# A change to a kernel

A Trainium2 kernel in Tile for eight cores. Each change is traced through the code before it is run; then its result is given, and at the end why.

## The inputs

From the reference program:

~~~python
D_MODEL = 1024
BATCH = 1
SEQ = 512
DEPTH = 2
N_HEADS_A = 8
HEAD_DIM_A = 64
WIDTH_A = N_HEADS_A * HEAD_DIM_A
DILATED_PATTERNS = ((128, 1), (512, 4), (2048, 16))
N_POOL_GROUPS = 4
POOL_WINDOWS = (2, 4, 8, 16)
WIDTH_B = D_MODEL // 2
POOL_GROUP_DIM = WIDTH_B // N_POOL_GROUPS
MIX_WIDTH_EVEN = WIDTH_A + WIDTH_B
IN_WIDTH_EVEN = 3 * WIDTH_A + WIDTH_B
REL_BUCKETS = 32
REL_MAX_DISTANCE = 2048
N_HEADS_C = 4
INNER_C = 2 * D_MODEL
HEAD_DIM_C = INNER_C // N_HEADS_C
CONV_WIDTH = 4
QKV_BLOCK = 4
MLSTM_CHUNK = 64
D_FF = 256 * ((8 * D_MODEL // 3 + 255) // 256)
FFN_RESIDUAL = 0.5
RMS_EPS = 1e-6
N_EVEN = (DEPTH + 1) // 2
N_ODD = DEPTH // 2
kernel_name = 'hybrid_dilated_pool_mlstm_macaron'
~~~

The reference program's inputs, by name, type and shape, before any split over the cores:

~~~text
x: bfloat16 [1, 512, 1024]
rel_bias: bfloat16 [32, 8]
norm_gains: bfloat16 [2, 3, 1024]
ffn_w_gate: bfloat16 [2, 2, 1024, 2816]
ffn_w_up: bfloat16 [2, 2, 1024, 2816]
ffn_w_down: bfloat16 [2, 2, 2816, 1024]
ev_w_in: bfloat16 [1, 1024, 2048]
ev_q_gain: bfloat16 [1, 64]
ev_k_gain: bfloat16 [1, 64]
ev_pool_w: bfloat16 [1, 4, 128, 128]
ev_pool_scale: bfloat16 [1, 512]
ev_w_out: bfloat16 [1, 1024, 1024]
od_w_in: bfloat16 [1, 1024, 4096]
od_conv_w: bfloat16 [1, 4, 2048]
od_conv_b: bfloat16 [1, 2048]
od_wq: bfloat16 [1, 512, 4, 4]
od_wk: bfloat16 [1, 512, 4, 4]
od_wv: bfloat16 [1, 512, 4, 4]
od_w_gates: bfloat16 [1, 6144, 8]
od_b_gates: bfloat16 [1, 8]
od_skip: bfloat16 [1, 2048]
od_out_gain: bfloat16 [1, 2048]
od_w_out: bfloat16 [1, 2048, 1024]
~~~

## The kernel

This version passes the check below. Parts that the changes do not touch are left out, as marked.

~~~python
import math
import numpy as np
import ml_dtypes
import concourse.bass as bass
from concourse import mybir
BF = mybir.dt.bfloat16
F32 = mybir.dt.float32
ACT = mybir.ActivationFunctionType
ALU = mybir.AluOpType
AX = mybir.AxisListType
S, D, P = 512, 1024, 128
DFF_L = 352
MT = [(0, 128), (128, 128), (256, 96)]
CH = 256
NCH = S // CH
EPS = 1e-6
ALL = ("core_a", "core_b", "hbm")
NEG = -30000.0
def input_shard_spec():
    return {
        "ffn_w_gate": (None, None, None, ALL),
        "ffn_w_up": (None, None, None, ALL),
        "ffn_w_down": (None, None, ALL, None),
        "od_w_out": (None, ALL, None),
    }
def _bucket(d):
    max_exact = 16
    df = np.maximum(d.astype(np.float32), np.float32(1.0))
    large = max_exact + (
        np.log(df / np.float32(max_exact)).astype(np.float32)
        / np.float32(math.log(2048 / max_exact)) * np.float32(16)
    ).astype(np.int32)
    large = np.minimum(large, 31)
    return np.where(d < max_exact, d, large)
# ... lines 35 to 66 left out
    def __init__(self):
        self.eng = dict.fromkeys("VATGSDR", 0.0)
        self.ready = {}
    def of(self, aps):
        return max([self.ready.get(a.tensor.name, 0.0) for a in aps], default=0.0)
    def send(self, dst, src):
        start = max(self.eng["G"], self.of([src])) + 0.55
        self.eng["G"] = start
        big = dst.free_size() * mybir.dt.size(dst.dtype) / 4096
        start = max(start, self.eng["R"])
        self.eng["R"] = start + 1.46 * big
        self.ready[dst.tensor.name] = start + 1.46 * big + 0.33
# ... lines 79 to 97 left out
    def __init__(self, e, kind, est):
        self.e, self.kind, self.est = e, kind, est
# ... lines 100 to 130 left out
def kernel(tc, ins, outs):
# ... lines 132 to 139 left out
    with ExitStack() as st:
# ... lines 141 to 150 left out
        drp = st.enter_context(tc.tile_pool(name="dram", bufs=1, space=bass.MemoryType.DRAM))
        def psum(dt=F32, n=512, name="ps"):
            return psp.tile([P, 512] if dt == F32 else [P, 1024], dt, name=name, tag="ps")
        est = _Estimate()
        V, A, T, G, SY = (_Eng(e, k, est) for e, k in (
            (nc.vector, "V"), (nc.scalar, "A"), (nc.tensor, "T"), (nc.gpsimd, "G"), (nc.sync, "S")))
        mm = T.matmul
        EXT = mybir.EngineType
        st.enter_context(tc.manual_schedule(engines={EXT.PE, EXT.Activation, EXT.DVE, EXT.Pool}))
        xn_in = [b2k.tile([P, D], BF, name=f"xin{t}", tag="b2k") for t in range(4)]
        eyeb = cp.tile([P, P], BF, name="eyeb")
        ngr = cp.tile([48, P], BF, name="ngr")
        eyef_t = cp.tile([P, P], F32, name="eyef")
        f32c = cp.tile([P, 256 + 128 + 32], F32, name="f32c")
# ... lines 165 to 170 left out
        def ld_x(t, q):
            q.dma_start(out=xn_in[t][:], in_=ins["x"][0][t * P:(t + 1) * P, :])
        wg, wu, wd = {}, {}, {}
        def gate(t):
            G.memset(t, 0.0)
        def ffn_tiles(l, j):
            wg[l, j] = wp.tile([P, 8, DFF_L], BF, name=f"wg{l}{j}", tag=f"wg{(2 * l + j) % 3}")
            wu[l, j] = wp.tile([P, 8, DFF_L], BF, name=f"wu{l}{j}", tag=f"wu{(2 * l + j) % 3}")
            wd[l, j] = wp.tile([P, 3, D], BF, name=f"wd{l}{j}", tag=f"wd{(2 * l + j) % 3}")
        def ld_g(l, j):
            SY.dma_start(out=wg[l, j][:], in_=ins["ffn_w_gate"][l, j].rearrange("(k p) f -> p k f", p=P))
        def ld_u(l, j):
            SY.dma_start(out=wu[l, j][:], in_=ins["ffn_w_up"][l, j].rearrange("(k p) f -> p k f", p=P))
        def ld_d(l, j):
            dv = ins["ffn_w_down"][l, j]
            SY.dma_start(out=wd[l, j][:, 0:2, :], in_=dv[0:256, :].rearrange("(m p) d -> p m d", p=P))
            SY.dma_start(out=wd[l, j][0:96, 2, :], in_=dv[256:352, :])
# ... lines 188 to 193 left out
        onesb = cp.tile([P, P], BF, name="onesb")
        V.memset(onesb[:], 1.0)
        warm = pwm.tile([P, 512], F32, name="warm")
# ... lines 197 to 206 left out
        xsl = cp.tile([P, 4, P], BF, name="xsl")
        SY.dma_start(out=xsl[:], in_=ins["x"][0][:, bass.ds(pid * 128, 128)].rearrange("(t p) d -> p t d", p=P))
        evr = cp.tile([8, P], BF, name="evr")
# ... lines 210 to 215 left out
        rb = cp.tile([32, 8], BF, name="rb")
        SY.dma_start(out=rb[:], in_=ins["rel_bias"][:, :])
        oh = b2k.tile([34, 640], BF, name="oh", tag="b2k")
        SY.dma_start(out=oh[:], in_=oh_d[:, :])
        pw = cp.tile([64, P], BF, name="pw")
        SY.dma_start(out=pw[:], in_=ins["ev_pool_w"][0].rearrange("g c d -> (g c) d")[bass.ds(pid * 64, 64), :])
        evw = wp.tile([P, 8, 4, 64], BF, name="evw")
        evsrc = ins["ev_w_in"][0].rearrange("(k p) c -> p k c", p=P)
        evo = wp.tile([P, D], BF, name="evo")
        evo2 = b2k.tile([P, D], BF, name="evo2", tag="b2k")
        SY.dma_start(out=evo2[:], in_=ins["ev_w_out"][0][bass.ds(hn * 128 + 512, 128), :])
        band = cp.tile([P, 3, P], BF, name="band")
        odr = cp.tile([112, P], BF, name="odr")
        bgrep = cp.tile([P, 8], BF, name="bgrep")
        wxm = wp.tile([P, 8, 512], BF, name="wxm")
        wz = wp.tile([P, 8, 256], BF, name="wz")
        odsrc = ins["od_w_in"][0].rearrange("(k p) c -> p k c", p=P)
        wo = wp.tile([P, 2, D], BF, name="wo")
        bdw = cp.tile([P, 3, 4, 4], BF, name="bdw")
        wgt = cp.tile([P, 3, 2, 8], BF, name="wgt")
        def pieces():
            for j in range(4):
                def f(j=j):
                    if j == 0:
                        gate(evw[0:1, 0, :, 0:1])
                    SY.dma_start(out=evw[:, :, j, :], in_=evsrc[:, :, bass.ds(pid * 64 + j * 512, 64)])
                yield f
            def f():
                gate(evo[0:1, 0:1])
                gate(band[0:1, 0, 0:1])
                SY.dma_start(out=evo[0:64, :], in_=ins["ev_w_out"][0][bass.ds(pid * 64, 64), :])
                SY.dma_start(out=band[:], in_=band_d[bass.ds(hn, 1)].rearrange("o b p t -> p (o b) t"))
# ... lines 248 to 253 left out
                        def f(t=t, src=src, k=k):
                            gate(t[0:1, k, 0:1])
                            SY.dma_start(out=t[:, k:k + 2, :], in_=src[:, k:k + 2, :])
# ... lines 257 to 259 left out
                    def f(m=m, o=o, n=n):
                        gate(wd[l, j][0:1, m, 0:1])
                        SY.dma_start(out=wd[l, j][0:n, m, :], in_=dv[o:o + n, :])
# ... lines 263 to 268 left out
                    def f(t=t, off=off, mul=mul, k=k):
                        gate(t[0:1, k, 0:1])
                        SY.dma_start(out=t[:, k:k + 4, :], in_=odsrc[:, k:k + 4, bass.ds(off * 256 + mul, 256)])
                    yield f
            for a in range(2):
                def f(a=a):
                    gate(wo[0:1, a, 0:1])
                    SY.dma_start(out=wo[:, a, :], in_=ins["od_w_out"][0][a * P:(a + 1) * P, :])
# ... lines 277 to 293 left out
        ones1 = cp.tile([P, 1], F32, name="ones1")
        V.memset(ones1[:], 1.0)
        mhalf = cp.tile([P, 2], F32, name="mhalf")
        V.memset(mhalf[:], -0.5)
        euler = cp.tile([P, 2], F32, name="euler")
        V.memset(euler[:], math.e)
        xs = sp.tile([P, S], F32, name="xs")
        rx = [[[sp.tile([P, 8, P], BF, name=f"rx{s}{c}{h}") for h in range(2)] for c in range(NCH)] for s in range(2)]
        ag = [[sp.tile([P, 8, CH], BF, name=f"ag{s}{c}") for c in range(NCH)] for s in range(2)]
        ssr = [[sp.tile([P, 8, 2], F32, name=f"ssr{s}{c}") for c in range(NCH)] for s in range(2)]
        gr = [sp.tile([P, 8, 4], F32, name=f"gr{c}") for c in range(NCH)]
        q2 = sp.tile([P, S], BF, name="q2")
        k2h = sp.tile([P, S], BF, name="k2h")
        k1l = sp.tile([64, S], BF, name="k1l")
        vz = sp.tile([P, 4, P], BF, name="vz")
        uz = sp.tile([P, 4, P], BF, name="uz")
        G.memset(vz[:], 0.0)
        G.memset(uz[:], 0.0)
        xm = sp.tile([P, 4, S + 4], BF, name="xm")
        xc = sp.tile([P, 4, S], BF, name="xc")
        vv = sp.tile([P, 4, 512], BF, name="vv")
        gcol = sp.tile([P, 4], F32, name="gcol")
        for a in range(4):
            G.memset(xm[:, a, 0:3], 0.0)
        def evac(i, o, i_):
            if i % 2 == 0:
                V.tensor_copy(o, i_)
            else:
                A.copy(o, i_)
        coln = cp.tile([P, 48], F32, name="coln")
        gown = cp.tile([P, 6], F32, name="gown")
        cole = cp.tile([P, 8], F32, name="cole")
        colo = cp.tile([P, 112], F32, name="colo")
        cols = cp.tile([P, 32], F32, name="cols")
        psc = cp.tile([P, 1], F32, name="psc")
        gqk = cp.tile([P, 1], F32, name="gqk")
        Tb = cp.tile([P, 512], BF, name="Tb")
        lo = cp.tile([34, P], BF, name="lo")
        pwT = cp.tile([P, P], BF, name="pwT")
        frd = drp.tile([P * 640], BF, name="frd")
        def prep0():
            pt = psum(BF)
            T.transpose(pt[:, 0:48], ngr[:], eyeb[0:48, 0:48])
            V.tensor_copy(coln[:], pt[:, 0:48])
        def prep_a():
            V.tensor_copy(gown[:], coln[:].rearrange("p (n k) -> p n k", k=8)[:, :, bass.ds(pid, 1)].rearrange("p n k -> p (n k)"))
            pt2 = psum(BF)
            for t in range(4):
                T.transpose(pt2[:, t * P:(t + 1) * P], xsl[:, t, :], eyeb[:])
            A.copy(xs[:], pt2[:, 0:512])
        def prep_b():
# ... lines 345 to 352 left out
            fr = b2k.tile([P, 640], BF, name="fr", tag="b2k")
# ... lines 354 to 359 left out
        def prep_b2():
            pt = psum(BF)
            T.transpose(pt[:, 0:64], pw[:], eyeb[0:64, 0:64])
            V.memset(pwT[:], 0.0)
            V.tensor_scalar(pwT[:, 64:128], pt[:, 0:64], psc[:, 0:1], None, ALU.mult)
            yield when(pwT[:], evo2[:])
            for h in range(2):
                ps = psum()
                mm(ps[:], lhsT=pwT[:], rhs=evo2[:, h * 512:(h + 1) * 512], start=True, stop=True)
                evac(h, evo[64:128, h * 512:(h + 1) * 512], ps[64:128, :])
        bd = cp.tile([P, 3, 4, P], BF, name="bd")
        bdT = cp.tile([P, 3, 4, P], BF, name="bdT")
        aqk = cp.tile([P, 4, P], BF, name="aqk")
        dg = cp.tile([P, 4, 4, P], BF, name="dg")
        gcx = cp.tile([P, 2, 2, 8], BF, name="gcx")
        cbh = cp.tile([P, 4], F32, name="cbh")
        sk = cp.tile([P, 4], F32, name="sk")
        bgc = cp.tile([P, 2], F32, name="bgc")
# ... lines 378 to 392 left out
        def prep_c1(j):
            for a in range(4):
                G.tensor_tensor(
                    bd[:, j, a, :].rearrange("p (g o) -> p g o", o=4),
                    bdw[:, j, a, :].unsqueeze(1).broadcast_to([P, 32, 4]),
                    m4.unsqueeze(2).broadcast_to([P, 32, 4]), ALU.mult)
                yield ("t", 1.0)
        def prep_c2(a):
            for tap in range(4):
                A.mul(dg[:, a, tap, :], eyeb[:], cols[:, tap * 4 + a: 1 + tap * 4 + a])
                yield ("t", 1.0)
        def prep_c3():
            for j in range(3):
                pt = psum(BF)
                for a in range(4 if j < 2 else 2):
                    T.transpose(pt[:, a * P:(a + 1) * P], bd[:, j, a, :], eyeb[:])
                n = 4 if j < 2 else 2
                evac(j, bdT[:, j, 0:n, :], pt[:, 0:n * P].rearrange("p (a c) -> p a c", a=n))
        def prep_c4():
            ps = psum()
            for a in range(4):
                mm(ps[:, a * P:(a + 1) * P], lhsT=bdT[:, 0, a, :], rhs=bdT[:, 1, a, :], start=True, stop=True)
            V.tensor_scalar(aqk[:].rearrange("p a c -> p (a c)"), ps[:], 0.25 * 512 ** -0.5, None, ALU.mult)
            ps = psum()
            for a in range(2):
                mm(ps[:, a * 8:a * 8 + 8], lhsT=bdT[:, 0, a, :], rhs=wgt[:, 0, a, :], start=True, stop=False)
                mm(ps[:, a * 8:a * 8 + 8], lhsT=bdT[:, 1, a, :], rhs=wgt[:, 1, a, :], start=False, stop=True)
                mm(ps[:, 16 + a * 8:24 + a * 8], lhsT=bdT[:, 2, a, :], rhs=wgt[:, 2, a, :], start=True, stop=True)
            V.tensor_scalar(gcx[:, 0].rearrange("p a o -> p (a o)"), ps[:, 0:16], 0.5, None, ALU.mult)
            V.tensor_copy(gcx[:, 1].rearrange("p a o -> p (a o)"), ps[:, 16:32])
        def halves(t):
            f = t[:].rearrange("p r f -> p (r f)")
            return [f[:, h * 1024:(h + 1) * 1024].rearrange("p (r f) -> p r f", r=8) for h in range(2)]
# ... lines 426 to 429 left out
        MM = 0.132
        xg0 = ag[1]
        def csl(c):
            return slice(c * CH, (c + 1) * CH)
        def when(*aps, urgent=False):
            return ("w", aps, urgent)
        def a2a(dst, src, rep=None):
            est.send(dst, src)
            sem = next(sems)
            if rep:
                inc = cc.remote_dma_broadcast_einops(dst, src, remote_sem=sem, repeat=rep)
            else:
                inc = cc.remote_dma_broadcast_einops(dst, src, remote_sem=sem, rearrange="R p S f -> S p R f")
            cc.wait_inc(sem, inc, acquire=[dst])
        def reduce8(dst, r):
            n = r.shape[-1]
            a1 = b2k.tile([P, 4, n], BF, name="rd1", tag="b2k")
            V.tensor_add(a1[:], r[:, 0:4], r[:, 4:8])
            a2 = b2k.tile([P, 2, n], F32, name="rd2", tag="b2k")
            V.tensor_add(a2[:], a1[:, 0:2], a1[:, 2:4])
            V.tensor_add(dst, a2[:, 0], a2[:, 1])
        def send_half(stage, c, jj, pss):
            po = k2.tile([P, 8, P], BF, name="po")
            for q in range(2):
                evac(q, po[:, q * 4:q * 4 + 4, :], pss[q][:].rearrange("p (a t) -> p a t", a=4))
            a2a(rx[stage % 2][c][jj][:], po[:])
        def exchange(stage, c, rr):
            s = stage % 2
            g = gown[:, stage + 1: stage + 2]
            gxs = t32.tile([P, CH], F32, name="gxs", tag="t32")
            A.mul(gxs[:], xs[:, csl(c)], g)
            if rr is not None:
                rq = t32.tile([P, CH], F32, name="rq", tag="t32")
                A.mul(rq[:], rr[:], 0.25)
                grr = t32.tile([P, CH], F32, name="grr", tag="t32")
                A.mul(grr[:], rq[:], g)
            acc = None
            for jj in range(2):
# ... lines 468 to 470 left out
                xg = k2.tile([P, P], BF, name="xg")
                if stage > 0:
                    a1 = h1k.tile([P, 4, P], BF, name="rd1", tag="h1k")
# ... lines 474 to 495 left out
            sq = k2.tile([P, CH], BF, name="sq")
# ... lines 497 to 501 left out
            ss = k2.tile([P, 2], F32, name="ss")
# ... lines 503 to 505 left out
        def norm_col(stage, c):
            s = (stage - 1) % 2
            me = k4.tile([P, 2], F32, name="me")
            V.tensor_reduce(me[:], ssr[s][c][:].rearrange("p r f -> p f r"), AX.X, ALU.add)
            rc = k4.tile([P, 2], F32, name="rc")
            G.tensor_tensor(rc[:], me[:], mhalf[:], ALU.pow)
            return me, rc
        def rep_rows(rc):
            ps = psum()
            for j in range(2):
                mm(ps[:, j * P:(j + 1) * P], lhsT=rc[:, j:j + 1].broadcast_to([P, P]), rhs=eyef, start=True, stop=True)
            rr = k4.tile([P, CH], F32, name="rr", bufs=3)
            A.copy(rr[:], ps[:, 0:CH])
            return rr
        def first_norm(c):
            ssq = k4.tile([P, 2], F32, name="ssq0")
# ... lines 522 to 537 left out
            for j in range(2):
                junk = b2k.tile([P, D], BF, name="junk", tag="b2k")
                A.activation(junk[:], xn_in[2 * c + j][:], ACT.Square, accum_out=ssq[:, j:j + 1])
            rc = k4.tile([P, 2], F32, name="rc")
# ... lines 542 to 544 left out
        def ffn_h(stage, c, l, j, res):
# ... lines 546 to 551 left out
            h = k2.tile([P, 3, CH], BF, name="h")
# ... lines 553 to 558 left out
            def proj(w, m, dst):
                o, n = MT[m]
                for k in range(8):
                    mm(dst[:n], lhsT=w[:, k, o:o + n], rhs=x[:, k, :], start=k == 0, stop=k == 7)
            def act(m):
                n = MT[m][1]
                gs[m] = t32.tile([P, CH], F32, name="gs", tag="t32")
                V.tensor_mul(gs[m][:n], pg[m][:n], rr[:n])
                th[m] = t32.tile([P, CH], F32, name="th", tag="t32")
                A.activation(th[m][:n], gs[m][:n], ACT.Tanh, scale=0.5)
            def glu(m):
                n = MT[m][1]
                V.scalar_tensor_tensor(th[m][:n], th[m][:n], 1.0, gs[m][:n], ALU.add, ALU.mult)
            def had(m):
                n = MT[m][1]
                V.tensor_mul(h[:n, m, :], th[m][:n], pu[m][:n])
# ... lines 575 to 625 left out
        def down_half(stage, c, jj, w_of):
            pss = []
            for q in range(2):
                ps = psum()
                pss.append(ps)
                for dd in range(4):
                    ops = w_of(q * 4 + dd)
                    for i, (lh, rh) in enumerate(ops):
                        mm(ps[:, dd * P:(dd + 1) * P], lhsT=lh, rhs=rh, start=i == 0, stop=i == len(ops) - 1)
            send_half(stage, c, jj, pss)
        def ffn(stage, c, l, j):
            res = {}
            yield from ffn_h(stage, c, l, j, res)
            h, w = res["h"], wd[l, j]
            yield when(h[:])
            yield from ffn_down(stage, c, h, w, res)
            yield from exchange(stage, c, res["rr"])
        def ev_mixer(stage, c):
            x = ag[(stage - 1) % 2][c]
            mix = [k2.tile([P, P], BF, name=f"mix{j}") for j in range(2)]
            me, rc = norm_col(stage, c)
            em = k4.tile([P, 2], F32, name="em")
            V.tensor_scalar(em[:], me[:], EPS, None, ALU.mult)
            pp, ssq = [], []
            for j in range(2):
# ... lines 651 to 654 left out
                sq = k2.tile([P, 64], F32, name="qsq")
                sv = k4.tile([P, 2], F32, name="ssq")
# ... lines 657 to 664 left out
            for j in range(2):
                i = c * 2 + j
                ps, sv = pp[j], ssq[j]
                qk = k2.tile([P, 4, 64], F32, name="qk")
# ... lines 669 to 687 left out
            for j in range(2):
# ... lines 689 to 695 left out
                mx = k4.tile([P, 1], F32, name="mx")
                V.tensor_reduce(mx[:], pl[:, 0:n], AX.X, ALU.max, negate=True)
                pr = h1k.tile([P, 512], BF, name="pr", tag="h1k")
                rsum = k4.tile([P, 1], F32, name="rsum")
# ... lines 700 to 718 left out
            for j in range(2):
# ... lines 720 to 725 left out
                t_ = h1k.tile([P, 512], BF, name="prT", tag="h1k")
# ... lines 727 to 743 left out
        def od_mixer(stage, c):
# ... lines 745 to 750 left out
            sz = h1k.tile([P, 2, CH], BF, name="sz", tag="h1k")
            def proj(w, a):
                ps = psum()
                for k in range(8):
                    mm(ps[:, 0:CH], lhsT=w[:, k, a * P:(a + 1) * P], rhs=x[:, k, :], start=k == 0, stop=k == 7)
                return ps
            def conv(a):
                pc = psum()
                for tap in range(4):
                    mm(pc[:, 0:CH], lhsT=dg[:, a, tap, :], rhs=xm[:, a, t0 + tap:t0 + tap + CH], start=tap == 0, stop=tap == 3)
                th = t32.tile([P, CH], F32, name="cth", tag="t32")
                A.activation(th[:], pc[:, 0:CH], ACT.Tanh, bias=cbh[:, a:a + 1], scale=0.5)
                u = t32.tile([P, CH], F32, name="cu", tag="t32")
                A.activation(u[:], pc[:, 0:CH], ACT.Identity, bias=cols[:, 16 + a:17 + a])
                return th, u
            def xcf(a, tu):
                V.scalar_tensor_tensor(xc[:, a, t0:t0 + CH], tu[0][:], 1.0, tu[1][:], ALU.add, ALU.mult)
# ... lines 768 to 791 left out
            gsend = k2.tile([P, 8, 4], F32, name="gsend")
# ... lines 793 to 799 left out
            for a in range(2):
                ps = proj(wz, a)
                zs = t32.tile([P, CH], F32, name="zs", tag="t32")
# ... lines 803 to 805 left out
                th = t32.tile([P, CH], F32, name="zth", tag="t32")
# ... lines 807 to 812 left out
            qp = b2k.tile([P, 4, CH], BF, name="qp", tag="b2k")
# ... lines 814 to 821 left out
            ga = k2.tile([P, 4], F32, name="ga")
# ... lines 823 to 826 left out
            ab = k2.tile([P, 2], F32, name="ab")
            V.scalar_tensor_tensor(ab[:], fcol, -1.0, fcol, ALU.mult, ALU.min)
            lf, y1, w1 = (k2.tile([P, 2], F32, name=n) for n in ("lf", "y1", "w1"))
# ... lines 830 to 855 left out
            pf = psum()
            mm(pf[:, 0:256], lhsT=lf[:, 0:1].broadcast_to([P, P]), rhs=trio, start=True, stop=False)
            mm(pf[:, 128:256], lhsT=lf[:, 1:2].broadcast_to([P, P]), rhs=tri, start=False, stop=True)
            pc2 = psum()
            mm(pc2[:, 0:1], lhsT=tri, rhs=lf[:, 0:1], start=True, stop=True)
            mm(pc2[:, 1:2], lhsT=onesf, rhs=lf[:, 0:1], start=True, stop=False)
            mm(pc2[:, 1:2], lhsT=tri, rhs=lf[:, 1:2], start=False, stop=True)
            if c:
                yield (("G", c - 1),)
            F = t32.tile([P, CH], F32, name="Frep", tag="t32")
            gg = gcol[:, 2 * c:2 * c + 2]
            if c == 0:
                V.tensor_copy(F[:], pf[:, 0:CH])
            else:
                car = fprev[c - 1][:, CH - 1:CH]
                V.tensor_scalar(F[:], pf[:, 0:CH], car, None, ALU.add)
            grep = t32.tile([P, CH], F32, name="grep", tag="t32")
            V.tensor_sub(grep[:], pi[:, 0:CH], F[:])
            Gm = t32.tile([P, CH], F32, name="Gm", tag="t32")
            ini = 0.0 if c == 0 else gprev[c - 1][:, CH - 1:CH]
            V.tensor_tensor_scan(Gm[:], grep[:], grep[:], ini, ALU.max, ALU.max)
            V.tensor_sub(gg, icol, pc2[:, 0:2])
            if c:
                V.tensor_scalar(gg, gg, car, None, ALU.subtract)
            fprev[c], gprev[c] = F, Gm
            mark.add(("G", c))
            yield when(Gm[:])
            ns = 2 * c + 2
            W = b2k.tile([P, 4, CH], BF, name="W", tag="b2k")
            Es = []
            for s in range(ns):
                lo_ = 128 if s == ns - 1 else 0
                E = t32.tile([P, CH], F32, name="E", tag="t32")
                jd = s - 2 * c
                if jd < 0:
                    A.activation(E[:], Gm[:], ACT.Exp, bias=gcol[:, s:s + 1], scale=-1.0)
                else:
                    dd = slice(jd * 128, jd * 128 + 128)
                    V.scalar_tensor_tensor(E[:, dd], Gm[:, dd], gcol[:, s:s + 1], mdiag, ALU.subtract, ALU.max)
                    if jd == 0:
                        V.tensor_scalar(E[:, 128:256], Gm[:, 128:256], gcol[:, s:s + 1], None, ALU.subtract)
                    A.activation(E[:, lo_:], E[:, lo_:], ACT.Exp, scale=-1.0)
                ps = psum()
                for a in range(4):
                    mm(ps[:, lo_:CH], lhsT=xc[:, a, s * P:(s + 1) * P], rhs=qp[:, a, lo_:], start=a == 0, stop=a == 3)
                yield when(E[:])
                V.tensor_mul(W[:, s, lo_:], ps[:, lo_:CH], E[:, lo_:])
            yield when(W[:])
            ml = t32.tile([1, CH], F32, name="ml", tag="t32")
            V.tensor_add(ml[:], F[0:1, :], Gm[0:1, :])
            pd = psum()
            for j in range(2):
                mm(pd[:, 4 + j:5 + j], lhsT=ml[0:1, j * P:(j + 1) * P], rhs=ones1[0:1, 0:1], start=True, stop=True)
            for j in range(2):
                n = 2 * c + j + 1
                for s in range(n):
                    mm(pd[:, j:j + 1], lhsT=W[:, s, j * P:(j + 1) * P], rhs=onesb[:, 0:1], start=s == 0, stop=s == n - 1)
            fl = k4.tile([P, 2], F32, name="fl")
            V.tensor_scalar(fl[:], pd[:, 4:6], -1.0, 25.0, ALU.mult, ALU.min)
            A.activation(fl[:], fl[:], ACT.Exp)
            dn = k4.tile([P, 2], F32, name="dn")
            V.tensor_scalar(dn[:], pd[:, 0:2], -1.0, None, ALU.mult)
            V.tensor_max(dn[:], dn[:], pd[:, 0:2])
            V.tensor_max(dn[:], dn[:], fl[:])
            V.scalar_tensor_tensor(dn[:], dn[:], EPS, dn[:], ALU.mult, ALU.mult)
            num = []
            sqs = []
            pre = []
            for a in range(2):
                p1 = t32.tile([P, CH], F32, name="pre", tag="t32")
                V.scalar_tensor_tensor(p1[:], xc[:, a, t0:t0 + CH], sk[:, a:a + 1], sz[:, a, :], ALU.mult, ALU.mult)
                pre.append(p1)
            for a in (0, 1, 2, 3):
                pn = psum()
                for s in range(ns):
                    lo_ = 128 if s == ns - 1 else 0
                    mm(pn[:, lo_:CH], lhsT=vv[:, s, a * P:(a + 1) * P], rhs=W[:, s, lo_:], start=s == 0, stop=s == ns - 1)
                sq = k4.tile([P, CH], BF, name="nsq")
                A.activation(sq[:], pn[:, 0:CH], ACT.Square)
                sqs.append(sq)
                if a < 2:
                    n1 = t32.tile([P, CH], F32, name="n1", tag="t32")
                    V.scalar_tensor_tensor(n1[:], pn[:, 0:CH], sk[:, 2 + a:3 + a], sz[:, a, :], ALU.mult, ALU.mult)
                    num.append(n1)
                yield when()
            yield when(sqs[3][:])
            pss = psum()
            for j in range(2):
                for a in range(4):
                    mm(pss[:, j:j + 1], lhsT=sqs[a][:, j * P:(j + 1) * P], rhs=onesb[:, 0:1], start=a == 0, stop=a == 3)
            V.scalar_tensor_tensor(dn[:], pss[:, 0:2], 1.0 / 512, dn[:], ALU.mult, ALU.add)
            G.tensor_tensor(dn[:], dn[:], mhalf[:], ALU.pow)
            yield when(dn[:])
            dr = rep_rows(dn)
            yield when(dr[:])
            y = [h1k.tile([P, 2, P], BF, name="y", tag="h1k") for _ in range(2)]
            for jj in range(2):
                hs = slice(jj * P, (jj + 1) * P)
                for a in range(2):
                    V.tensor_mul(num[a][:, hs], num[a][:, hs], dr[:, hs])
                    V.tensor_add(y[jj][:, a], num[a][:, hs], pre[a][:, hs])
                yield when(y[jj][:])
                down_half(stage, c, jj, lambda d: [(wo[:, a, d * P:(d + 1) * P], y[jj][:, a]) for a in range(2)])
            yield from exchange(stage, c, None)
        def last_ffn(stage, c, l, j):
            res = {}
            yield from ffn_h(stage, c, l, j, res)
            h, rc = res["h"], res["rc"]
            rq = k4.tile([P, 2], F32, name="rq4")
            V.tensor_scalar(rq[:], rc[:], 0.25, None, ALU.mult)
            pt = psum()
            for jj in range(2):
                T.transpose(pt[:, jj * P:(jj + 1) * P], xs[:, c * CH + jj * P:c * CH + (jj + 1) * P], eyef)
            xst = t32.tile([P, CH], F32, name="xst", tag="t32")
            A.copy(xst[:], pt[:, 0:256])
            w = wd[l, j]
            po = k2.tile([P, 2, 8, P], BF, name="po")
            yield when()
            s = stage % 2
            half = []
            pss = {}
            for jj in range(2):
                for hh in range(2):
                    ps = pss[jj, hh] = psum()
                    for m in range(2):
                        mm(ps[:], lhsT=h[:, m, jj * P:(jj + 1) * P], rhs=w[:, m, hh * 512:(hh + 1) * 512], start=m == 0, stop=False)
                if jj == 0:
                    res["tail"][0]()
            yield when(h[:])
            for jj in range(2):
                for hh in range(2):
                    ps = pss[jj, hh]
                    mm(ps[:], lhsT=h[:96, 2, jj * P:(jj + 1) * P], rhs=w[:96, 2, hh * 512:(hh + 1) * 512], start=False, stop=True)
                    evac(hh, po[:, jj, hh * 4:hh * 4 + 4, :], ps[:].rearrange("p (a d) -> p a d", a=4))
                a2a(rx[s][c][jj][:], po[:, jj])
            yield when(rx[s][c][0][:], urgent=True)
            yo = k2.tile([P, CH], BF, name="yo")
            for jj in range(2):
                sl = slice(jj * P, (jj + 1) * P)
                acc = psum()[:, 0:P]
                for k in range(8):
                    mm(acc, lhsT=eyeb[:], rhs=rx[s][c][jj][:, k, :], start=k == 0, stop=k == 7)
                V.scalar_tensor_tensor(yo[:, sl], acc, rq[:, jj:jj + 1], xst[:, sl], ALU.mult, ALU.add)
                a2a(agl[c][jj], yo[:, sl], "R p f -> S p R f")
                (SY if jj else A).dma_start(out=out[0][c * CH + jj * P:c * CH + (jj + 1) * P, :].rearrange("t (r d) -> t r d", r=8),
                             in_=agl[c][jj])
                yield when(rx[s][c][1][:], urgent=True)
        mark = set()
        prog = {}
        def stream(c):
            prog[c] = -1
            yield when(xn_in[2 * c][:])
            if c == 0:
                prep0()
                mark.add(("p0",))
            else:
                yield (("p0",),)
            prog[c] = 0
            yield from ffn(0, c, 0, 0)
            if c:
                mark.add(("s0",))
            prog[c] = 1
            yield from ev_mixer(1, c)
            prog[c] = 2
            yield from ffn(2, c, 0, 1)
            prog[c] = 3
            yield from ffn(3, c, 1, 0)
            prog[c] = 4
            yield from od_mixer(4, c)
            prog[c] = 5
            yield from last_ffn(5, c, 1, 1)
        def loader():
            yield ("t", 9)
            for n, f in enumerate(pieces()):
                if n >= 16:
                    yield (("s0",),)
                f()
                if n == 15 + 1:
                    mark.add(("small",))
                yield ("t", 0.8 if n < 5 else 1.9)
        def prep():
            yield ("t", 10)
            prep_a()
            yield ("t", 6)
            yield from prep_b()
            yield ("t", 3)
            yield from prep_b2()
            yield (("small",),)
            yield ("t", 8)
            prep_c0()
            yield ("t", 1)
            for j in range(3):
                yield from prep_c1(j)
            prep_c3()
            yield ("t", 2)
            prep_c4()
            yield ("t", 2)
            for a in range(4):
                yield from prep_c2(a)
        streams = [[0.0, loader(), True, -1], [0.0, prep(), True, -2], [0.0, stream(0), False, 0], [0.0, stream(1), False, 1]]
        rank = {-1: -1, 0: 0, 1: -0.5, 2: 2, 3: 3, 4: 4, 5: 5}
        waits = {}
        while streams:
            clock = est.eng["T"]
            run = [e for e in streams if e[3] not in waits or waits[e[3]] in mark]
            last = min((e for e in run if e[3] >= 0), key=lambda e: (rank[prog.get(e[3], 0)], e[3]), default=None)
            ent = min(run, key=lambda e: (max(e[0] - (0.1 if e[2] else 0.9 if e is last else 0.2), clock), not e[2], rank[prog.get(e[3], 0)], e[3]))
            idle = ent[0] - clock
            if idle > 0.5 and clock > 8:
                for _ in range(int((idle - 0.3) / 0.066)):
                    mm(warm[:, 0:P], lhsT=onesb[:], rhs=onesb[:], start=True, stop=True)
            waits.pop(ent[3], None)
            try:
                step = next(ent[1])
            except StopIteration:
                streams.remove(ent)
                continue
            if step[0] == "w":
                ent[0] = est.of(step[1])
                ent[2] = step[2]
            elif step[0] == "t":
                ent[0] = max(ent[0], est.eng["T"]) + step[1]
            else:
                if step[0] not in mark:
                    waits[ent[3]] = step[0]
~~~

## The check

Each version is built for the chip and then run in the instruction-level simulator with its race detector on. The run must end, and the outputs must be finite and agree with the reference within bounds. A version can fail by a data race, a semaphore race, a deadlock, NaN or inf, wrong values, a read of memory that it has not written, or a refusal by the build. The simulator fills memory that was never written with NaN and refuses most reads of bytes that still belong to an earlier tile. Tile gives a tile its slot at its first write; tiles of one tag take their slots in the order in which the code first writes them, while other ready work may be reordered; a deadlock over slots is found when the kernel is built. The race detector takes semaphore waits and drains, with what follows from them, as order. Queue order serves between TensorE's matmuls and transposes, except in the row-tile case below; on another engine it does not order a compute instruction's write after an earlier compute instruction's read, whatever the distance. It also counts as data races, when nothing orders them, two engines on one PSUM bank and 32-partition quadrant, reads included; two matmuls from different row tiles of one tiling mode into one bank and quadrant; and two Pool instructions in which different Q7 cores both read or both write the same 16 partitions, the cores being counted from each operand's start partition. A wait on an engine's compute instruction covers its earlier compute instructions. Most reads of SBUF or PSUM bytes last written under another tensor's name are refused, padding included.

## Change 1, to the kernel above

~~~diff
--- before.py
+++ after.py
@@ -1053,7 +1053,7 @@
             for a in range(4):
                 yield from prep_c2(a)
         streams = [[0.0, loader(), True, -1], [0.0, prep(), True, -2], [0.0, stream(0), False, 0], [0.0, stream(1), False, 1]]
-        rank = {-1: -1, 0: 0, 1: -0.5, 2: 2, 3: 3, 4: 4, 5: 5}
+        rank = {-1: -1, 0: 0, 1: -0.5, 2: 2, 3: 3, 4: 2.5, 5: 2.2}
         waits = {}
         while streams:
             clock = est.eng["T"]
~~~

### Trace

1. The diff has one hunk. `rank` changes its values for progress 4 (from 4 to 2.5) and 5 (from 5 to 2.2). No tile, bank, semaphore, shape or operand changes. The dictionary is read in `last = min(...)` and in the tie-break of `ent = min(run, ...)`, so only the order in which generators emit instructions and the `warm` matmuls put between them can change.

2. Old values favour the stream that lags: stage 3 (3) beat 4 (4), and 4 beat 5. New values reverse this. Stream 0 at stage 4 (2.5) beats stream 1 at stage 3 (3), and stage 5 (2.2) beats 4 (2.5). Stage 2 (2) still beats both. The 0.9 allowance of `e is last` also moves to the leading stream.

3. First trips: until some stream executes `prog[c] = 4`, every key looked up in `rank` is -1, 0, 1, 2 or 3, and their values are all unchanged. Emission is therefore identical up to that point. The estimate and the `warm` matmuls agree too, and the two versions diverge only afterwards.

4. Does every lookup find a key? `prog` takes -1 to 5, and all seven keys remain. The loader and prep entries use `prog.get(e[3], 0)`, giving rank 0. They carry `True` in the urgent place, which precedes rank in the tuple, so neither is newly pushed behind a mixer by rank.

5. Can stream 1 read od_mixer state before stream 0 has written it? For c=1, `ini` is `gprev[0]` and `car` is `fprev[0]`; both come after `yield (("G", c - 1),)`. The mark is added after `fprev[c], gprev[c] = F, Gm`. Stream 1 sits in `waits` until ("G", 0) is in `mark`. The `W` loop for c=1 reads `xc` and `vv` for s=0..3; its reads follow that same gate. The mark does not itself show the `vv` writes, because lines 768 to 791 and 830 to 855 are left out.

6. Could stream 1 overtake at the convolution? For c=1 it reads `xm` from column 256, where columns 256 to 258 belong to chunk 0. At equal rank the index prefers stream 0, and once stream 0 is at 4 or 5 the new ranks favour it further. The change pushes toward writer first.

7. Are stage-5 weights emitted in time? `loader` advances by 1.9 of estimated T time per piece and is urgent. The (1,1) tiles use tag index 3 % 3 = 0, the slot of (0,0), and pieces from n=16 wait for ("s0",), set after stream 1's first FFN, long before stage 4. An earlier stage 5 narrows the distance in time. Part of `pieces` is left out, so the exact last time cannot be formed.

8. Can the order close a slot cycle? `F` and `Gm` of c=0 have tag t32 and are read by c=1 later. Between them and that read, stream 0 writes two `E`, `ml`, two `pre`, two `n1` and then `gxs`; stream 1 writes four `cth`/`cu` pairs and two `zs`/`zth` pairs, then its own `F`, `grep` and `Gm`, with perhaps stage-3 `gs`/`th` and the exchange's `gxs`, `rq` and `grr` before. Engines run in emitted order, so a t32 write that needs F's slot ahead of c=1's read would wait for ever. A longer lead of stream 0 increases this count. The buffer count is in left-out lines 141 to 150.

9. How much longer is the lead? Rank decides only when both adjusted ready times fall below `clock` and urgency is equal; `last` shifts 0.7. Stream 0 stops at `yield when(Gm[:])`, each `E`, `W`, `sqs`, `dn`, `dr` and at its exchange, and stream 1 fills those gaps. The lead grows by part of a stage. This suspicion remains open rather than shown.

10. PSUM and semaphores: `psum()` rotates one tag with dependencies derived from the emitted trace. `a2a` takes `next(sems)` and waits with `acquire=[dst]`, and all eight cores emit the same sequence, since scheduling uses the estimate and not `pid`. Each chunk keeps its own `rx`, `ag` and `ssr`.

11. Weighing: no value, operand or unmarked printed read changes. Races would need a missing dependency, which reordering does not remove. The leading danger is a t32 slot deadlock through `fprev[0]`/`gprev[0]`, possible but unproved; a late weight load ranks behind it. The riskiest access, c=1 reading `fprev[0]`, is ordered by `yield (("G", c - 1),)`. The forecast is a narrow pass.

Verdict before the run: it passes the check (chance of passing: 58 in 100).

### Result

The version passed the check.

## Why change 1 passed

A near version read memory that it had not written, or went out of bounds:

~~~text
concourse.bass_interp.WorkerFailure: Worker process crashed during simulation: 1 (exit code 1), 2 (exit code 1), 3 (exit code 1), 5 (exit code 1), 6 (exit code 1), 7 (exit code 1), 8 (exit code 1)
Worker 1 raised RuntimeError: Attempt to read data for sbuf tensor dg_271 (id: 78) accessed memory that's uninitialized
(The other workers' errors are in this exception's `raised`, and on stderr.)
~~~

From that version to this one:

~~~diff
--- before.py
+++ after.py
@@ -1054,5 +1054,5 @@
                 yield from prep_c2(a)
         streams = [[0.0, loader(), True, -1], [0.0, prep(), True, -2], [0.0, stream(0), False, 0], [0.0, stream(1), False, 1]]
-        rank = {-1: -1, 0: 0, 1: -0.5, 2: -0.6, 3: -0.7, 4: -0.8, 5: -0.9}
+        rank = {-1: -1, 0: 0, 1: -0.5, 2: 2, 3: 3, 4: 2.5, 5: 2.2}
         waits = {}
         while streams:
~~~

The weak place is the `prep` stream. `conv` in `od_mixer` reads `dg[:, a, tap, :]`, which `prep_c2` writes with `A.mul`, and no printed mark orders the two. Only emission order puts the write first, and `rank` helps to choose it.

`prep` starts urgent, but the `when` in `prep_b` already sets `ent[2]` to False, `yield when(pwT[:], evo2[:])` in `prep_b2` does so again, and its later `"t"` steps leave it so. From then on it competes as rank 0. It also waits for `("small",)`, which comes after `("s0",)`, so `prep_c2` is emitted only after stream 1 has finished its first FFN.

Here ranks 2, 3, 2.5 and 2.2 all exceed 0, so `prep` wins every tie against a stream in stages 2 to 5 that is not itself urgent. Until the first `prog[c] = 4` the emission equals that of the passing kernel.

In the near version the differing line gives -0.6 to -0.9. Stages 2 to 5 then win those ties over `prep`, and a `conv` read of `dg` is emitted before its write, so Tile has no write to order it after. The message, `dg_271` uninitialized, fits; `conv` is the only printed reader of `dg`. The deciding rule comes from the code: the tie-break tuple and the cleared urgent flag.

On a chip. No chip run of this version is shown, and a pass in the simulator leaves that open.

The trace in hindsight. The passing forecast rested on steps 5 and 11, which closed c=1's read of `fprev[0]`; the place the near run exposed, `dg`, was never examined.

Step 4 is false: the prep entry does not keep "`True` in the urgent place", because the `when` in `prep_b`, and again the one in `prep_b2`, makes it False. Its rank, 0, then decides ties with streams that are not urgent, and it still wins those against stages 4 and 5 here because 2.5 and 2.2 exceed 0.

Step 11 named `fprev[0]` as riskiest, though it has a mark and `dg` has none. It is also false that no unmarked printed read is touched and that reordering does not remove a dependency: the read of `dg` in `conv` is unmarked, and a read emitted before its write has no write to wait for.

Step 5 errs in a detail: the `W` loop reads `xc` but not `vv`, which is read in the later `pn` loop, still after the gate.

The recounted numbers hold: 0.9 less 0.2 is 0.7, and 3 % 3 is 0.

Step 8 rested on the left-out buffer count and step 7 on left-out `pieces`. The result settles both doubts for this version: no slot deadlock, and no weight read too early.

To carry over. When a change reweights a scheduler that chooses emission order, list the setup writes that no mark orders before their readers, and follow the setup stream's urgent flag and rank through every yield to see that it still wins its ties.
